# A change to a kernel

A Trainium2 kernel in Tile. Each change is traced through the code before it is run; then its result is given, and at the end why.

## The inputs

From the reference program:

~~~python
D_MODEL = 2048
BATCH = 1
SEQ = 256
DEPTH = 2
GRID_W = 64
CTX_LEN = 256
N_MIXERS = 2
N_LRU = (DEPTH + 1) // 2
N_ATT = DEPTH // 2
LRU_WIDTH = D_MODEL
LRU_BLOCKS = 16
LRU_BLOCK = LRU_WIDTH // LRU_BLOCKS
LRU_C = 8.0
CONV_W = 4
CONV_PAD = (2, 1)
ATT_HEAD_DIM = 64
ATT_HEADS = D_MODEL // (2 * ATT_HEAD_DIM)
ATT_V_DIM = 2 * ATT_HEAD_DIM
ATT_WIDTH = ATT_HEADS * ATT_V_DIM
ROPE_FREQS = ATT_HEAD_DIM // 4
ROPE_BASE = 10000.0
Q_BLOCK = 128
EPS = 1e-6
D_MIX = D_MODEL
SGU_WIDTH = D_MIX // 2
SGU_GROUPS = 8
SGU_GROUP_DIM = SGU_WIDTH // SGU_GROUPS
CHUNK = 128
ATTN_WIDTH = D_MIX - SGU_WIDTH
HEAD_DIM = 128
N_Q_HEADS = ATTN_WIDTH // HEAD_DIM
N_KV_HEADS = 2
KV_WIDTH = N_KV_HEADS * HEAD_DIM
ROPE_THETA = 10000.0
SPLIT_POINTS = (
    SGU_WIDTH,
    2 * SGU_WIDTH,
    3 * SGU_WIDTH,
    3 * SGU_WIDTH + ATTN_WIDTH,
    3 * SGU_WIDTH + ATTN_WIDTH + KV_WIDTH,
    3 * SGU_WIDTH + ATTN_WIDTH + 2 * KV_WIDTH,
)
KV_START = SPLIT_POINTS[3]
def setup_inputs(seed=0):
    out = dict(first_inputs(seed))
    for name, value in second_inputs(seed + 1).items():
        if name != "x":
            out[name + "_2"] = value
    return out
def setup_inputs(seed=0):
    import zlib
    import numpy as np
    out = dict(_drawn_inputs(seed))
    spreads = {}
    factors = {'lru_conv_b': 2.991,
     'lru_gate_b': 8.0,
     'att_q_norm': 8.0,
     'att_k_norm': 8.0,
     'att_lambda': 8.0,
     'att_subln': 5.278,
     'ctx_2': 6.038,
     'norm_w_2': 8.0,
     'b_mod_2': 7.638,
     'b_sgu_2': 8.0,
     'v_norm_w_2': 8.0,
     'q_norm_w_2': 8.0,
     'k_norm_w_2': 8.0}
    for name, (base, spread) in spreads.items():
        noise = np.random.default_rng([zlib.crc32(name.encode()), seed]).standard_normal(out[name].shape)
        drawn = base * np.exp(spread * noise) if base else spread * noise
        out[name] = __import__('jax').numpy.asarray(drawn.astype(out[name].dtype))
    for name, factor in factors.items():
        out[name] = (out[name] * factor).astype(out[name].dtype)
    return out
~~~

## The kernel

This version passes the check below. Parts that the changes do not touch are left out, as marked.

~~~python
import math
from contextlib import ExitStack
import numpy as np
import concourse.bass as bass
import concourse.tile as tile
from concourse import mybir
from concourse._compat import with_exitstack
F32 = mybir.dt.float32
F32R = mybir.dt.float32r
AF = mybir.ActivationFunctionType
ALU = mybir.AluOpType
AX = mybir.AxisListType
PSUM = bass.MemoryType.PSUM
DRAM = bass.MemoryType.DRAM
P = 128
D = 2048
KT = D // P
T = 512
CTX = slice(0, 256)
LAT = slice(256, 512)
EPS = 1e-6
# ... lines 22 to 27 stand in the diff
    def __init__(self, ctx, tc, a, out):
        self.ctx, self.tc, self.nc, self.a, self.out = ctx, tc, tc.nc, a, out
        pool = lambda name, **k: ctx.enter_context(tc.tile_pool(name=name, **k))
        self.const = pool("const", bufs=1)
        self.act = pool("act", bufs=KT)
        self.wp = pool("wp", bufs=1)
        self.msc = pool("msc", bufs=1)
        self.dram = pool("dram", bufs=1, space=DRAM)
        self.pacc = pool("pacc", bufs=4, space=PSUM)
        self.paux = pool("paux", bufs=3, space=PSUM)
        self.pmod = pool("pmod", bufs=1, space=PSUM)
        self.n = 0
        self.xd = self.dram.tile([4, P, 4, T], F32, tag="xd", name="xd")
        self.modv, self.ab = {}, {}
        self.raw0, self.nraw, self.acc, self.ahead = None, 0, None, None
        self.clock, self.bg = 0.0, []
        self.mq, self.rate, self.credit = iter(()), 0.0, 0.0
    def nm(self, s):
        self.n += 1
        return f"{s}_{self.n}"
    def mm(self, out, x, y, start, stop):
# ... lines 49 to 52 left out
        self.clock += max(n, 64) / 2400.0 * (1 if x.dtype == F32R else 4)
    def tr(self, out, x):
        self.nc.tensor.transpose(out, x, self.ident)
        self.clock += 0.11
    def spawn(self, gen, delay=0.0):
        self.bg.append([self.clock + delay, gen])
    def step(self):
        for e in list(self.bg):
            if e[0] <= self.clock:
                dt = next(e[1], None)
                if dt is None:
                    self.bg.remove(e)
                else:
                    e[0] = self.clock + dt
    def drain(self, until=lambda: False):
        while self.bg and not until():
            self.clock = max(self.clock, min(e[0] for e in self.bg))
            self.step()
    def hp(self, off=2500):
        return self.tc.high_priority(offset=off)
    def aux(self):
        return self.paux.tile([P, 512], F32, tag="aux", name=self.nm("aux"))
    def more_raw(self, pool):
        self.raw0 = lambda: pool.tile([P, 2, 512], F32, tag="raw0", name=self.nm("raw0"), bufs=8)
    def raw(self):
        if self.raw0 is not None:
            self.nraw += 1
            if self.nraw % 15 < 8:
                return self.raw0()
        return self.wp.tile([P, 2, 512], F32, tag="raw", name=self.nm("raw"), bufs=self.RB)
    def consts(self):
# ... lines 84 to 89 left out
        rows = [
# ... lines 91 to 96 left out
        rt = self.wp.tile([P, 4, P], F32, tag="whi", name="rows", bufs=self.WB)
        for i, srcs in enumerate(rows):
            r = 0
            for x in srcs:
                v = x.rearrange("r (t p) -> (r t) p", p=P) if x.shape[1] != P else x
                nr = v.shape[0]
                nc.sync.dma_start(out=rt[r:r + nr, i], in_=v)
# ... lines 104 to 116 left out
        self.sc = []
        for b in range(2):
            t = c.tile([P, KT, 32], F32, name=f"sc{b}")
            nc.gpsimd.memset(t, 0.0)
            self.sc.append(t)
        self.vec = []
        for i in range(4):
            ps = self.aux()
            self.tr(ps[:, :P], rt[:, i])
            vt = c.tile([P, P], F32, name=f"vec{i}")
            nc.vector.tensor_copy(vt, ps[:, :P])
            self.vec.append(vt)
            if i == 0:
                th = c.tile([P, 64], F32, name="thc")
                nc.scalar.activation(th, vt[:, 0:64], AF.Tanh, scale=0.5)
                nc.vector.tensor_scalar(th, th, 0.5, 0.5, op0=ALU.mult, op1=ALU.add)
                for b in range(2):
                    for j in range(2):
                        o = 32 * b + 16 * j
                        nc.vector.tensor_tensor(self.sc[b][:, :, j], vt[:, o:o + 16], th[:, o:o + 16], op=ALU.mult)
                yield
        v0, v1, v2, v3 = self.vec
        self.normg = [v0[:, 64 + 16 * l:80 + 16 * l] for l in range(4)]
        self.modb = [v1[:, 0:48], v1[:, 48:96], v2[:, 0:48], v2[:, 48:96]]
        self.lam = v1[:, 96:128]
        self.convb = v2[:, 96:112]
        self.vnw = [v2[:, 112 + 8 * l:120 + 8 * l] for l in range(2)]
        self.convw = [v3[:, 16 * j:16 * j + 16] for j in range(4)]
        self.gateb = v3[:, 64:128]
        for l in range(4):
            self.modv[l] = c.tile([P, 48, 2], F32, name=f"modv{l}")
            self.ab[l] = c.tile([P, KT, 2], F32, name=f"amul{l}")
    def mod_w(self, l):
        return self.a["mod_w"][l] if l < 2 else self.a["w_mod_2"][l - 2]
    def mod_mm(self, ps, sc, rt, start, stop):
# ... lines 152 to 180 stand in the diff
        ps = self.pmod.tile([P, 512], F32, tag="mod", name=self.nm("mod"))
        for kt in range(KT):
            rt = []
            for h in range(2):
                x = self.raw()
                c0 = part * D + 1024 * h
                nc.sync.dma_start(out=x.rearrange("p g n -> p (g n)"), in_=W[kt * P:(kt + 1) * P, c0:c0 + 1024])
                rt += [x[:, 0], x[:, 1]]
            self.mod_mm(ps, [sc[:, kt, :]] * 4, rt, kt == 0, kt == KT - 1)
            if kt < KT - 1:
                yield
        ms = self.msc.tile([P, 512], F32, tag="ms", name=self.nm("ms"))
        with self.hp():
            nc.scalar.activation(ms, ps, AF.Copy)
        yield "pause"
        p2 = self.pmod.tile([P, 512], F32, tag="mod", name=self.nm("mod"))
        for j in range(4):
            self.tr(p2[:, j * P:(j + 1) * P], ms[:, j * P:(j + 1) * P])
        k = 16 * part
        mv = self.modv[l][:, k:k + 16, :]
        with self.hp(300000):
            for c in range(2):
                nc.vector.tensor_tensor(
                    mv[:, :, c].rearrange("p (g j) -> p g j", j=4),
                    p2.rearrange("p (j g r) -> p r g j", g=4, r=32)[:, c],
                    self.modb[l][:, k:k + 16].rearrange("p (g j) -> p g j", j=4), op=ALU.add)
        if part == 1:
            nc.vector.scalar_tensor_tensor(
                self.ab[l], mv, 1.0, self.normg[l].unsqueeze(2).to_broadcast([P, 16, 2]),
                op0=ALU.add, op1=ALU.mult)
        yield
    def mod_half(self, l, part, h):
        nc = self.nc
        W, sc = self.mod_w(l), self.sc[l // 2]
        ps = self.pmod.tile([P, 512], F32, tag="mod", name=self.nm("mod"))
        for kt in range(0, KT, 2):
            rt = []
            for i in range(2):
                x = self.raw()
                c0 = part * D + 1024 * h
                nc.sync.dma_start(out=x.rearrange("p g n -> p (g n)"),
                                  in_=W[(kt + i) * P:(kt + i + 1) * P, c0:c0 + 1024])
                rt += [x[:, 0], x[:, 1]]
            self.mod_mm(ps, [sc[:, kt + i // 2, :] for i in range(4)], rt, kt == 0, kt == KT - 2)
            yield
        ms = self.msc.tile([P, 512], F32, tag="ms", name=self.nm("ms"))
        with self.hp():
            nc.scalar.activation(ms, ps, AF.Copy)
        yield "pause"
        p2 = self.pmod.tile([P, 512], F32, tag="mod", name=self.nm("mod"))
        for j in range(4):
            self.tr(p2[:, j * P:(j + 1) * P], ms[:, j * P:(j + 1) * P])
        k = 16 * part + 8 * h
        pv = p2.rearrange("p (j i g r) -> p r i g j", j=4, g=2, r=32)
        with self.hp(300000):
            for c in range(2):
                mv = self.modv[l][:, k:k + 8, c].rearrange("p (g j) -> p g j", j=4)
                nc.vector.tensor_tensor(
                    mv, pv[:, c, 0], self.modb[l][:, k:k + 8].rearrange("p (g j) -> p g j", j=4), op=ALU.add)
                nc.vector.tensor_tensor(mv, mv, pv[:, c, 1], op=ALU.add)
        yield
    def mod_dve(self, pool, l, part, conds=(0, 1), half=(0, 1)):
        self.more_raw(pool)
        nc = self.nc
        W, sc = self.mod_w(l), self.sc[l // 2]
        for h in half:
            acc = pool.tile([P, 2, 1024], F32, tag="macc", name=self.nm("macc"))
            xs = []
            for kt in range(KT + AHEAD):
                if kt < KT:
                    x = self.raw().rearrange("p g n -> p (g n)")
                    c0 = part * D + 1024 * h
# ... lines 253 to 265 left out
            ps = self.pmod.tile([P, 512], F32, tag="mod", name=self.nm("mod"))
# ... lines 267 to 275 left out
            p2 = self.pmod.tile([P, 512], F32, tag="mod", name=self.nm("mod"))
# ... lines 277 to 287 left out
    def mod_queue(self, parts, ticks, n):
        def gen():
            for p in parts:
                yield from p
        self.mq, self.rate, self.credit = gen(), n / ticks, 0.0
# ... lines 293 to 299 left out
        for _ in range(n):
            next(self.mq, None)
    def mod_flush(self):
        for _ in self.mq:
            pass
    def shift(self, l, kt, cond):
# ... lines 306 to 308 left out
    def scale(self, l, kt, cond):
# ... lines 310 to 314 left out
    def rows(self, W, kt, c0):
        rt = self.raw()
        self.nc.sync.dma_start(
            out=rt, in_=W[kt * P:(kt + 2) * P, c0:c0 + 512].rearrange("(k p) n -> p k n", p=P))
        return [rt[:, 0], rt[:, 1]]
    def weights(self, W, kc, c0):
        rt, self.ahead = self.ahead, None
        if rt is None:
            rt = self.rows(W, 4 * kc, c0) + self.rows(W, 4 * kc + 2, c0)
# ... lines 324 to 329 left out
    def gemm(self, W, c0, outs, acts, order=(0, 1, 2, 3), pre=None, spare=0):
        ps = [self.aux() if i < spare else self.pacc.tile([P, 512], F32, tag="acc", name=self.nm("acc"))
              for i in range(len(outs))]
        n = 0
        for kc in order:
            if pre is not None:
                pre(kc)
            ws = self.weights(W, kc, c0)
            for i in range(4):
                ah, al = acts(4 * kc + i)
                if pre is None and i == 0:
                    self.tick()
                wh, wl = next(ws)
                for p, o in zip(ps, outs):
                    if o[0] == "cm":
                        _, j, lo, hi = o
                        s = slice(j * P, (j + 1) * P)
                        trip = [(wh[:, s], ah[:, lo:hi]), (wh[:, s], al[:, lo:hi]), (wl[:, s], ah[:, lo:hi])]
                        dst = p[:, :hi - lo]
                    else:
                        s = slice(o[1] * P, (o[1] + 1) * P)
                        trip = [(ah[:, s], wh), (ah[:, s], wl), (al[:, s], wh)]
                        dst = p
                    for q, (x, y) in enumerate(trip):
                        self.mm(dst, x, y, n == 0 and q == 0, n == 15 and q == 2)
                    self.step()
                n += 1
        return ps
    def new_act(self):
        return (self.act.tile([P, T], F32R, tag="ah", name=self.nm("ah")),
                self.act.tile([P, T], F32R, tag="al", name=self.nm("al")))
    def to_acts(self, zs, s):
        cache = {}
        def get(kt):
            if kt not in cache:
                self.drain(lambda: zs[kt] is not None)
                zh, zl = self.new_act()
                self.split(zh[:, s], zl[:, s], zs[kt])
                cache[kt] = zh, zl
            return cache[kt]
        return get
    def square_in(self, pool, x):
        nc = self.nc
        if self.acc is None:
            self.acc = pool.tile([P, T], F32, tag="sqacc", name=self.nm("sqacc"))
            nc.scalar.activation(self.acc, x, AF.Square)
        else:
            s = pool.tile([P, T], F32, tag="sq", name=self.nm("sq"), bufs=4)
            nc.scalar.activation(s, x, AF.Square)
            nc.vector.tensor_tensor(self.acc, self.acc, s, op=ALU.add)
    def rstd_bcast(self, pool, ss):
        with self.hp(200000):
            r = self.rsqrt(pool, ss, 4, 1.0 / D, EPS)
        self.fill(FILL[1])
        p2 = self.aux()
        for t in range(4):
            self.mm(p2[:, t * P:(t + 1) * P], r[:, t:t + 1].to_broadcast([P, P]), self.ident, True, True)
        return p2
    def rstd(self, pool):
        self.fill(FILL[0])
        ps = self.aux()
        for t in range(4):
            self.mm(ps[:, t:t + 1], self.acc[:, t * P:(t + 1) * P], self.ones[:, 0:1], True, True)
        self.acc = None
        rb = self.rstd_bcast(pool, ps[:, 0:4])
        self.fill(FILL[2])
        return rb
    def rsqrt(self, pool, src, n, mul, add):
        nc = self.nc
        v = pool.tile([P, n], F32, tag=f"rs{n}", name=self.nm("rs"), bufs=3)
        nc.vector.tensor_scalar(v, src, mul, add, op0=ALU.mult, op1=ALU.add)
# ... lines 401 to 407 stand in the diff
        first = k < 2
        with self.hp(200000 if first else 0):
# ... lines 410 to 421 stand in the diff
    def x_tile(self, pool):
        return pool.tile([P, 4, T], F32, tag="x", name=self.nm("x"), bufs=4)
    def load_tokens(self, src, tt, col0, xs):
        nc = self.nc
        for q in range(4):
            if q % 2 == 0:
                rt = self.raw().rearrange("p k n -> p (k n)")
                nc.sync.dma_start(out=rt, in_=src[tt * P:(tt + 1) * P, q * 512:q * 512 + 1024])
            ps = self.aux()
            for j in range(4):
                k = 4 * (q % 2) + j
                self.tr(ps[:, j * P:(j + 1) * P], rt[:, k * P:(k + 1) * P])
            dst = xs[q][:, :, col0:col0 + P]
            pv = ps.rearrange("p (k n) -> p k n", n=P)
            if q % 2:
                nc.vector.tensor_copy(dst, pv)
            else:
                nc.scalar.activation(dst, pv, AF.Copy)
            yield 0.5
    def spill(self, xs, s, queue):
        for g in range(4):
            queue.dma_start(out=self.xd[g, :, :, s], in_=xs[g][:, :, s])
    def unspill(self, x, g, s):
        (self.nc.sync if g > 1 else self.nc.scalar).dma_start(out=x[:, :, s], in_=self.xd[g, :, :, s])
    def next_acts(self, l, xp, xs, spill, mods, W, c0):
        self.ahead = self.rows(W, 0, c0) + self.rows(W, 2, c0)
        self.mod_flush()
        self.mod_queue(*mods)
        rb = self.rstd(xp)
        acts = [self.modulate(xp, l, k, xs[k // 4][:, k % 4], rb) for k in range(KT)]
        self.spill(xs, spill, self.nc.scalar)
        self.raw0 = None
        return lambda kt: acts[kt]
    def w_out(self, l, W, ps, acts, xs, order, s, fin):
        nc = self.nc
        sp = (0, 2) if s.start == 0 else (2,) if l == 1 else ()
        for g in range(4):
            if g < 3:
                self.unspill(xs[g + 1], g + 1, s)
            if g:
                ps = self.gemm(W, g * 512, self.cm(s), acts, order, spare=3 if g in sp else 0)
            with self.hp(200000 if g == 3 else 2500):
                for j in (3, 0, 1, 2) if g in sp else range(4):
                    k = 4 * g + j
                    x = xs[g][:, j]
                    for cond, cs in ((1, CTX), (0, LAT)):
                        if cs.start < s.start:
                            continue
                        po = ps[j][:, cs.start - s.start:cs.stop - s.start]
                        nc.vector.scalar_tensor_tensor(x[:, cs], po, self.gate(l, k, cond), x[:, cs],
                                                       op0=ALU.mult, op1=ALU.add)
                    fin(k)
    @staticmethod
    def cm(s):
        return [("cm", j, s.start, s.stop) for j in range(4)]
    def lru_consts(self, pool):
        nc = self.nc
        t = [pool.tile([P, 32], F32, name=f"lc{i}") for i in range(6)]
        e, z, z2, acc, sp, m = t
        nc.vector.tensor_scalar(m, self.lam, -1.0, None, op0=ALU.mult)
        nc.vector.tensor_tensor(e, self.lam, m, op=ALU.min)
        nc.gpsimd.tensor_tensor(z, self.ebase, e, op=ALU.pow)
        nc.vector.tensor_scalar(e, z, 2.0, None, op0=ALU.add)
        nc.vector.reciprocal(e, e)
        nc.vector.tensor_tensor(z, z, e, op=ALU.mult)
        nc.vector.tensor_tensor(z2, z, z, op=ALU.mult)
        nc.vector.memset(acc, 0.0)
        for k in range(9, 0, -1):
            nc.vector.scalar_tensor_tensor(acc, acc, 1.0 / (2 * k + 1), z2, op0=ALU.add, op1=ALU.mult)
        nc.vector.scalar_tensor_tensor(acc, acc, 1.0, z, op0=ALU.add, op1=ALU.mult)
        nc.vector.tensor_scalar(m, m, 0.0, None, op0=ALU.max)
        nc.vector.scalar_tensor_tensor(sp, acc, 2.0, m, op0=ALU.mult, op1=ALU.add)
        self.sp_a = pool.tile([P, 32], F32, name="sp_a")
        nc.vector.tensor_scalar(self.sp_a, sp, -4.0, None, op0=ALU.mult)
        self.sp_t = pool.tile([P, 32], F32, name="sp_t")
        nc.vector.tensor_scalar(self.sp_t, sp, 2.0, None, op0=ALU.mult)
        self.hgb = pool.tile([P, 64], F32, name="hgb")
        nc.vector.tensor_scalar(self.hgb, self.gateb, 0.5, None, op0=ALU.mult)
    def layer0(self):
# ... lines 501 to 520 stand in the diff
                sq = xp.tile([P, 1024], F32, tag="sq0", name=self.nm("sq"))
                nc.scalar.activation(sq, rt, AF.Square, accum_out=ss[:, tt, q:q + 1])
                for h in range(2):
                    ps = self.aux()
                    for j in range(4):
                        self.tr(ps[:, j * P:(j + 1) * P], rt[:, (4 * h + j) * P:(4 * h + j + 1) * P])
                    nc.vector.tensor_copy(xs[2 * q + h][:, :, tt * P:(tt + 1) * P],
# ... lines 528 to 587 stand in the diff
        gw, xcs, bufs = {}, {}, {}
        def evac(j):
            with self.hp():
                nc.scalar.activation(us[j][:, :, 2:258], ps[j].rearrange("p (s t) -> p s t", s=2), AF.Copy)
        def conv(j):
            kt = 4 * g + j
            u = us[j]
            xc = lp.tile([P, T], F32, tag="xc", name=self.nm("xc"), bufs=2)
            xc2 = xc.rearrange("p (s t) -> p s t", s=2)
            with self.hp():
# ... lines 598 to 602 left out
                xh = lp.tile([P, T], F32R, tag="xch", name=self.nm("xch"), bufs=2)
                xl = lp.tile([P, T], F32R, tag="xcl", name=self.nm("xcl"), bufs=1)
                self.split(xh, xl, xc)
                nc.vector.tensor_scalar(xc, xc, 0.5, None, op0=ALU.mult)
            xcs[j] = xc, xh, xl
        def begin(jp):
            rt = self.raw().rearrange("p a (b n e) -> p (a b) n e", b=2, e=P)
            for dg in range(4):
                n = 4 * g + 2 * jp
                nc.sync.dma_start(out=rt[:, dg], in_=gsrc[:, dg, n:n + 2, :])
            for jj in range(2):
                gh = lp.tile([P, 4, P], F32R, tag="gh", name=self.nm("gh"), bufs=2)
                gl = lp.tile([P, 4, P], F32R, tag="gl", name=self.nm("gl"), bufs=2)
                self.split(gh, gl, rt[:, :, jj])
                gw[2 * jp + jj] = gh, gl
            bufs[jp] = [[lp.tile([P, 2, T], F32, tag=f"{s}{d}", name=self.nm(s)) for d in range(2)]
                        for s in ("at", "th", "bx")]
        def gates(j, d):
            jp, jj = divmod(j, 2)
            gh, gl = gw[j]
            at, th, bx = bufs[jp]
            xc, xh, xl = xcs[j]
            kt = 4 * g + j
            tg = []
            for gi in range(2):
                i = 2 * d + gi
                pg = self.aux()
# ... lines 630 to 633 left out
                t = lp.tile([P, T], F32, tag="tg", name=self.nm("tg"), bufs=2)
                with self.hp():
                    nc.scalar.activation(t, pg, AF.Tanh, bias=self.hgb[:, b:b + 1], scale=0.5)
                tg.append(t)
            q = slice(16 * d + kt, 16 * d + kt + 1)
            nc.scalar.activation(at[d][:, jj], tg[0], AF.Exp, bias=self.sp_a[:, q], scale=self.sp_a[:, q])
            nc.scalar.activation(th[d][:, jj], tg[0], AF.Tanh, bias=self.sp_t[:, q], scale=self.sp_t[:, q])
            nc.vector.scalar_tensor_tensor(bx[d][:, jj], tg[1], 1.0, xc, op0=ALU.add, op1=ALU.mult)
        def scans(jp):
            at, th, bx = bufs[jp]
            for d in range(2):
                nc.scalar.activation(th[d], th[d], AF.Sqrt)
                nc.vector.scalar_tensor_tensor(th[d], at[d], 1.0, th[d], op0=ALU.add, op1=ALU.mult)
# ... lines 647 to 653 stand in the diff
                nc.vector.tensor_tensor_scan(hb[:, 255::-1], A[:, 255::-1], B[:, 255::-1], 0.0,
                                             op0=ALU.mult, op1=ALU.add)
                nc.vector.tensor_tensor_scan(hb[:, 511:255:-1], A[:, 511:255:-1], B[:, 511:255:-1], hb[:, 0:1],
                                             op0=ALU.mult, op1=ALU.add)
# ... lines 658 to 664 stand in the diff
        yield 7.0
        for jp in range(2):
            for jj in range(2):
                for d in range(2):
                    gates(2 * jp + jj, d)
                    yield 2.0
                if jp == 0:
                    conv(2 + jj)
            scans(jp)
# ... lines 674 to 680 left out
    def rope_consts(self, pool, name, g, nf, mul):
# ... lines 682 to 687 left out
        if mul != 1.0:
            nc.vector.tensor_scalar(g, g, mul, None, op0=ALU.mult)
# ... lines 690 to 698 left out
    def normrope(self, pool, ps, n, gd, rc, t, out, late=0):
# ... lines 700 to 702 left out
        with self.hp():
            nc.scalar.activation(out, ps, AF.Copy)
        with self.hp(-late):
# ... lines 706 to 708 left out
            ss = pool.tile([P, ng], F32, tag=f"ss{ng}", name=self.nm("ss"), bufs=4)
            nc.vector.tensor_reduce(ss, grp(sq), axis=AX.X, op=ALU.add)
            r = self.rsqrt(pool, ss, ng, 1.0 / gd, EPS)
            nc.vector.tensor_tensor(grp(out), grp(out), r.unsqueeze(2).to_broadcast([P, ng, gd]), op=ALU.mult)
            if t < 2:
                nc.vector.tensor_tensor(grp(out), grp(out), g.unsqueeze(1).to_broadcast([P, ng, gd]), op=ALU.mult)
# ... lines 715 to 719 left out
            for h in range(2):
                nc.vector.tensor_tensor(v5(sq)[:, :, :, h], v5(out)[:, :, :, 1 - h],
                                        sv[:, :, h].unsqueeze(1).to_broadcast([P, ng, 2, f]), op=ALU.mult)
# ... lines 723 to 726 left out
        ps = self.aux()
# ... lines 728 to 735 left out
    def silu2(self, dst, ps):
        with self.hp():
            self.nc.scalar.activation(dst, ps, AF.Tanh, scale=0.5)
            self.nc.vector.scalar_tensor_tensor(dst, dst, 1.0, ps, op0=ALU.add, op1=ALU.mult)
    def layer1(self, acts):
        nc, a, tc = self.nc, self.a, self.tc
        W, Wo = a["att_w_in"][0], a["att_w_out"][0]
        lam_init = 0.8 - 0.6 * math.exp(-0.3)
        with tc.tile_pool(name="l1", bufs=1, reuse_waits="tile") as lp:
            qc = self.rope_consts(lp, "rope1", self.bcast(lp, "qg", a["att_q_norm"][0]), 16, 64 ** -0.5)
            kc = self.rope_consts(lp, "rope1", self.bcast(lp, "kg", a["att_k_norm"][0]), 16, 1.0)
# ... lines 747 to 759 left out
            zs, zdone = [None] * KT, [None] * KT
# ... lines 761 to 763 left out
            def kvq(g, W):
                c0 = 512 * g
                kr, vs, qr = [], [], []
                ps = self.gemm(WIN, 2048 + c0, tm, acts)
                self.drain(lambda: not g or "k" in flags[g - 1])
# ... lines 769 to 773 left out
                self.drain(lambda: not g or "c" in flags[g - 1])
# ... lines 775 to 785 left out
            def gate(g):
                sg = []
                for p in self.gemm(W, 6144 + 512 * g, self.cm(LAT), acts):
                    x = lp.tile([P, 256], F32, tag="sg", name=self.nm("sg"), bufs=4)
# ... lines 790 to 806 left out
            self.drain(lambda: zdone[11] is not None)
            gate(3)
            acts = self.to_acts(zdone, LAT)
            ps = self.gemm(Wo, 0, self.cm(LAT), acts)
            self.drain()
        with tc.tile_pool(name="x2", bufs=1, reuse_waits="tile") as xp:
            xs = [self.x_tile(xp) for _ in range(4)]
# ... lines 814 to 819 left out
            def fin(k):
                if k == 4:
                    self.drain()
# ... lines 823 to 829 left out
    def diff_group(self, lp, h0, kr, qr, vs, zs, flags, W):
        nc = self.nc
        kq, at, ex = {}, {}, {}
# ... lines 833 to 865 left out
        def B(j, qt):
            if qt == 0:
                at[j] = (lp.tile([P, 4, 256], F32R, tag="ath", name=self.nm("ath")),
# ... lines 869 to 884 left out
        def norm():
# ... lines 886 to 896 left out
            for j in range(4):
                rb = self.aux()[:, :256]
# ... lines 899 to 935 left out
        nc.scalar.activation(t, t, AF.Tanh, scale=GELU_C)
        nc.vector.scalar_tensor_tensor(t, t, 1.0, x, op0=ALU.add, op1=ALU.mult)
        return t
    def layer2(self, l, acts):
        nc, a, tc = self.nc, self.a, self.tc
        li = l - 2
        full = l == 2
        W, Wo = a["w_in_2"][li], a["w_out_2"][li]
        tl = [0, 1, 2, 3] if full else [2, 3]
        s = slice(0, T) if full else LAT
        N = s.stop - s.start
        cm, tm = self.cm(s), [("tm", t) for t in tl]
        order = (2, 3, 0, 1)
        with tc.tile_pool(name=f"l{l}", bufs=1, reuse_waits="tile") as lp:
            zs = [lp.tile([P, N], F32, tag="z", name=self.nm("z"), bufs=KT) for _ in range(KT)]
            zdone = [None] * KT
            with tc.tile_pool(name=f"l{l}a", bufs=1, reuse_waits="tile") as ap:
                qc = self.rope_consts(ap, "rope2", self.bcast(ap, self.nm("qg"), a["q_norm_w_2"][li]), 32, 128 ** -0.5)
                kc = self.rope_consts(ap, "rope2", self.bcast(ap, self.nm("kg"), a["k_norm_w_2"][li]), 32, 1.0)
# ... lines 955 to 972 left out
                for h in range(2):
# ... lines 974 to 980 left out
                    self.drain()
# ... lines 982 to 985 left out
                self.drain()
            with tc.tile_pool(name=f"l{l}s", bufs=1, reuse_waits="tile") as sp:
# ... lines 988 to 1000 left out
                for h in range(2):
# ... lines 1002 to 1005 left out
                    for p in self.gemm(W, 1024 + 512 * h, tm, acts):
# ... lines 1007 to 1010 left out
                        ss = sp.tile([P, 4], F32, tag="vss", name=self.nm("vss"), bufs=3)
# ... lines 1012 to 1022 left out
                    self.drain(lambda: len(done) == 4)
# ... lines 1024 to 1028 left out
                self.drain()
                acts = self.to_acts(zdone, s)
                ps = self.gemm(Wo, 0, cm, acts, order, spare=3 if full else 0)
        with tc.tile_pool(name=f"x{l + 1}", bufs=1, reuse_waits="tile") as xp:
            xs = [self.x_tile(xp) for _ in range(4)]
# ... lines 1034 to 1042 left out
            self.drain()
# ... lines 1044 to 1061 left out
    def gqa_group(self, ap, tl, kt, qr, vs, h, zs, zdone):
        nc = self.nc
        W = 1.2
        N = P * len(tl)
# ... lines 1066 to 1068 left out
        qt, at, ex, po = {}, {}, {}, {}
# ... lines 1070 to 1092 left out
        def B(u):
            j, i = units[u]
            nk = 4 if tl[i] >= 2 else 2
            if i % 2 == 0:
                at[j, i // 2] = tuple(ap.tile([P, 4, 256], F32R, tag=t, name=self.nm(t), bufs=1)[:, :nk]
# ... lines 1098 to 1102 left out
        def C(u):
            j, i = units[u]
            half = i // 2
# ... lines 1106 to 1179 left out
def kernel(**inputs):
# ... lines 1181 to 1188 left out
    outs = [nc.dram_tensor(f"out_{i}_dram", shape, mybir.dt.from_np(np.dtype(dt)), kind="ExternalOutput").ap()
# ... lines 1190 to 1194 left out
~~~

## The check

Each version is built for the chip and then run in the instruction-level simulator with its race detector on. The run must end, and the outputs must be finite and agree with the reference within bounds. A version can fail by a data race, a semaphore race, a deadlock, NaN or inf, wrong values, a read of memory that it has not written, or a refusal by the build. The simulator fills memory that was never written with NaN and refuses most reads of bytes that still belong to an earlier tile. Tile gives a tile its slot at its first write; tiles of one tag take their slots in the order in which the code first writes them, while other ready work may be reordered; a deadlock over slots is found when the kernel is built.

## Change 1, to the kernel above

~~~diff
--- before.py
+++ after.py
@@ -22,6 +22,7 @@
 GELU_C = math.sqrt(2.0 / math.pi)
 AHEAD = 3
 FILL = 5, 2, 2
+STEP = 1.2
 class Net:
     WB = 4
     RB = 7
@@ -152,29 +153,40 @@
         for g in range(4):
             self.nc.tensor.matmul(ps[32 * g:32 * g + 32, :], sc[g], rt[g], start=start, stop=stop)
         self.clock += 0.9
-    def mod_chunk(self, l, ch, ps):
-        nc = self.nc
-        W, sc = self.mod_w(l), self.sc[l // 2]
+    def rows_product(self, W, c0, vec, m, dst):
+        nc = self.nc
+        if m < 32:
+            ps = self.aux()
+            nc.vector.memset(ps, 0.0)
+        else:
+            ps = self.pmod.tile([P, 512], F32, tag="mod", name=self.nm("mod"))
         for kc in range(4):
-            rt = self.rows(W, 4 * kc, ch * 512) + self.rows(W, 4 * kc + 2, ch * 512)
-            self.mod_mm(ps, [sc[:, 4 * kc + g, :] for g in range(4)], rt, kc == 0, kc == 3)
-            yield
+            rt = self.rows(W, 4 * kc, c0) + self.rows(W, 4 * kc + 2, c0)
+            for g in range(4):
+                nc.tensor.matmul(ps[32 * g:32 * g + m, :], vec(4 * kc + g), rt[g], start=kc == 0, stop=kc == 3)
+            self.clock += 0.9
+            yield 1.0
         ms = self.msc.tile([P, 512], F32, tag="ms", name=self.nm("ms"))
         with self.hp():
             nc.scalar.activation(ms, ps, AF.Copy)
-        yield
+        yield 1.0
         p2 = self.aux()
         for j in range(4):
             self.mm(p2[:, 2 * j:2 * j + 2], ms[:, j * P:(j + 1) * P], self.sel, True, True)
+        with self.hp():
+            dst(p2[:, 0:8].rearrange("p (j c) -> p j c", c=2))
+    def mod_chunk(self, l, ch):
+        nc = self.nc
         mv = self.modv[l][:, 4 * ch:4 * ch + 4, :]
-        nc.vector.tensor_tensor(
-            mv, p2[:, 0:8].rearrange("p (j c) -> p j c", c=2),
-            self.modb[l][:, 4 * ch:4 * ch + 4].unsqueeze(2).to_broadcast([P, 4, 2]), op=ALU.add)
-        if 4 <= ch < 8:
-            k = 4 * (ch - 4)
-            nc.vector.scalar_tensor_tensor(
-                self.ab[l][:, k:k + 4, :], mv, 1.0,
-                self.normg[l][:, k:k + 4].unsqueeze(2).to_broadcast([P, 4, 2]), op0=ALU.add, op1=ALU.mult)
+        def dst(sums):
+            nc.vector.tensor_tensor(
+                mv, sums, self.modb[l][:, 4 * ch:4 * ch + 4].unsqueeze(2).to_broadcast([P, 4, 2]), op=ALU.add)
+            if 4 <= ch < 8:
+                k = 4 * (ch - 4)
+                nc.vector.scalar_tensor_tensor(
+                    self.ab[l][:, k:k + 4, :], mv, 1.0,
+                    self.normg[l][:, k:k + 4].unsqueeze(2).to_broadcast([P, 4, 2]), op0=ALU.add, op1=ALU.mult)
+        yield from self.rows_product(self.mod_w(l), 512 * ch, lambda k: self.sc[l // 2][:, k, :], 32, dst)
     def mod_part(self, l, part):
         nc = self.nc
         W, sc = self.mod_w(l), self.sc[l // 2]
@@ -401,7 +413,7 @@
         r = pool.tile([P, n], F32, tag=f"rr{n}", name=self.nm("rr"), bufs=3)
         nc.gpsimd.tensor_tensor(r, v, self.epow[:, :n], op=ALU.pow)
         return r
-    def modulate(self, pool, l, k, x, rb):
+    def modulate(self, pool, l, k, x, rb, shift=True):
         nc = self.nc
         ah, al = self.new_act()
         t = pool.tile([P, T], F32, tag="ht", name=self.nm("ht"), bufs=3)
@@ -410,12 +422,15 @@
             nc.vector.tensor_tensor(t, x, rb, op=ALU.mult)
             for cond, s in ((1, CTX), (0, LAT)):
                 mul, add = self.scale(l, k, cond), self.shift(l, k, cond)
-                if first:
+                if not shift:
+                    nc.scalar.activation(ah[:, s], t[:, s], AF.Copy, scale=mul)
+                    nc.vector.tensor_scalar(t[:, s], t[:, s], mul, None, op0=ALU.mult)
+                elif first:
                     nc.scalar.activation(ah[:, s], t[:, s], AF.Identity, bias=add, scale=mul)
                     nc.vector.tensor_scalar(t[:, s], t[:, s], mul, add, op0=ALU.mult, op1=ALU.add)
                 else:
                     nc.scalar.activation(t[:, s], t[:, s], AF.Identity, bias=add, scale=mul)
-            if not first:
+            if shift and not first:
                 nc.scalar.activation(ah, t, AF.Copy)
             nc.vector.tensor_tensor(al, t, ah.bitcast(F32), op=ALU.subtract)
         return ah, al
@@ -501,20 +516,71 @@
         nc, a, tc = self.nc, self.a, self.tc
         W, Wo = a["lru_w_in"][0], a["lru_w_out"][0]
         ALL = slice(0, T)
+        with tc.tile_pool(name="l0o", bufs=1, reuse_waits="tile") as op:
+            acts = self.layer0_start(op, W, ALL)
+            zs, zdone = [None] * KT, [None] * KT
+            with tc.tile_pool(name="l0", bufs=1, reuse_waits="tile") as lp:
+                self.lru_consts(lp)
+                self.mod_queue([self.mod_part(0, 2), self.mod_part(1, 1), self.mod_half(1, 0, 0)], 27, 46)
+                def finish(g, ts):
+                    for j, t in enumerate(ts):
+                        kt = 4 * g + j
+                        nc.vector.scalar_tensor_tensor(zs[kt], zs[kt], 0.5, t, op0=ALU.mult, op1=ALU.mult)
+                        zdone[kt] = zs[kt]
+                def group0():
+                    yield from self.late_shift(op, W, 0, self.up, lambda u: u[:, :, 2:258])
+                    yield from self.lru_group(op, lp, 0, None, zs)
+                    yield from self.late_shift(op, W, 2048, self.sg, lambda t: t.rearrange("p (s t) -> p s t", s=2))
+                    ts = []
+                    for j in range(4):
+                        t = lp.tile([P, T], F32, tag=("tg", "xc")[j // 2], name=self.nm("tg"), bufs=2)
+                        self.silu2(t, self.sg[j])
+                        ts.append(t)
+                    finish(0, ts)
+                self.spawn(group0())
+                for g in range(1, 4):
+                    ps = self.gemm(W, g * 512, self.cm(ALL), acts)
+                    self.drain()
+                    self.spawn(self.lru_group(op, lp, g, ps, zs), 0.0)
+                    self.step()
+                    ps2 = self.gemm(W, 2048 + g * 512, self.cm(ALL), acts)
+                    self.drain()
+                    ts = []
+                    for j in range(4):
+                        t = lp.tile([P, T], F32, tag=("tg", "xc")[j // 2], name=self.nm("tg"), bufs=2)
+                        self.silu2(t, ps2[j])
+                        ts.append(t)
+                    finish(g, ts)
+                acts = self.to_acts(zdone, ALL)
+                ps = self.gemm(Wo, 0, self.cm(ALL), acts, spare=3)
+        with tc.tile_pool(name="x1", bufs=1, reuse_waits="tile") as xp:
+            xs = [self.x_tile(xp) for _ in range(4)]
+            self.unspill(xs[0], 0, ALL)
+            self.mod_flush()
+            self.mod_queue([self.mod_dve(xp, 1, 0, half=(1,)), self.mod_dve(xp, 1, 2, (0,))], 11, 54)
+            self.w_out(0, Wo, ps, acts, xs, (0, 1, 2, 3), ALL,
+                       lambda k: self.square_in(xp, xs[k // 4][:, k % 4]))
+            return self.next_acts(1, xp, xs, LAT, ([self.mod_part(*p) for p in ((2, 1), (2, 0))], 70, 30),
+                                  a["att_w_in"][0], 2048)
+    def layer0_start(self, op, W, ALL):
+        nc, a, tc = self.nc, self.a, self.tc
+        self.up = []
+        for i in range(4):
+            u = op.tile([P, 2, 259], F32, name=f"upad{i}")
+            nc.gpsimd.memset(u, 0.0)
+            self.up.append(u)
         with tc.tile_pool(name="x0", bufs=1, reuse_waits="tile") as xp:
             xs = [self.x_tile(xp) for _ in range(4)]
             consts = self.consts()
             next(consts)
-            self.more_raw(xp)
             rts = []
             for src in (a["ctx"][0], a["x"][0]):
                 for tt in range(2):
                     for q in range(2):
-                        rt = self.raw0().rearrange("p k n -> p (k n)")
+                        rt = self.raw().rearrange("p k n -> p (k n)")
                         nc.sync.dma_start(out=rt, in_=src[tt * P:(tt + 1) * P, q * 1024:q * 1024 + 1024])
                         rts.append(rt)
             next(consts)
-            self.nraw = 7
             ss = xp.tile([P, 4, 2], F32, name="ss0")
             for i, rt in enumerate(rts):
                 tt, q = divmod(i, 2)
@@ -528,60 +594,50 @@
                                           ps.rearrange("p (k n) -> p k n", n=P))
             next(consts, None)
             nc.vector.tensor_tensor(ss[:, :, 0], ss[:, :, 0], ss[:, :, 1], op=ALU.add)
-            rb = self.rstd_bcast(xp, ss[:, :, 0])
-            acts = []
-            def mods():
+            rb = xp.tile([P, T], F32, name="rb")
+            nc.vector.tensor_copy(rb, self.rstd_bcast(xp, ss[:, :, 0]))
+            def mods(shift, acts, ready):
                 for kc in range(4):
-                    ps = self.pmod.tile([P, 512], F32, tag="mod", name=self.nm("mod")), self.aux()
-                    yield from self.mod_chunk(0, 4 + kc, ps[0])
-                    yield from self.mod_chunk(0, kc, ps[1])
+                    yield from self.mod_chunk(0, kc if shift else 4 + kc)
+                    while not ready(kc):
+                        yield 1.0
                     for k in range(4 * kc, 4 * kc + 4):
-                        acts.append(self.modulate(xp, 0, k, xs[kc][:, k % 4], rb))
-                    yield
-            bg = mods()
+                        acts.append(self.modulate(xp, 0, k, xs[kc][:, k % 4], rb, shift))
+                    yield 1.0
+            plain, full, at = [], [], [0]
+            bg = mods(False, plain, lambda kc: True)
             def pre(kc):
-                while len(acts) < 4 * kc + 4:
+                while len(plain) < 4 * kc + 4:
                     next(bg)
-                self.bg = [[0.0, (0.0 for _ in bg)]]
-            ps = self.gemm(W, 0, self.cm(ALL), acts.__getitem__, pre=pre)
-            self.bg, self.raw0 = [], None
+                self.bg = [[self.clock, bg]]
+            def pre2(kc):
+                at[0] = kc
+                if kc == 0:
+                    self.spawn(mods(True, full, lambda kc: at[0] > kc))
+            for j, p in enumerate(self.gemm(W, 0, self.cm(ALL), plain.__getitem__, pre=pre)):
+                with self.hp():
+                    nc.scalar.activation(self.up[j][:, :, 2:258], p.rearrange("p (s t) -> p s t", s=2), AF.Copy)
+            self.sg = []
+            for p in self.gemm(W, 2048, self.cm(ALL), plain.__getitem__, pre=pre2):
+                t = op.tile([P, T], F32, tag="z", name=self.nm("sg"), bufs=KT)
+                with self.hp():
+                    nc.scalar.activation(t, p, AF.Copy)
+                self.sg.append(t)
+            at[0] = 4
+            self.drain()
             self.spill(xs, ALL, nc.sync)
-        acts = acts.__getitem__
-        with tc.tile_pool(name="l0", bufs=1, reuse_waits="tile") as lp:
-            self.lru_consts(lp)
-            self.up = []
-            for i in range(4):
-                u = lp.tile([P, 2, 259], F32, name=f"upad{i}")
-                nc.gpsimd.memset(u, 0.0)
-                self.up.append(u)
-            zs, zdone = [None] * KT, [None] * KT
-            self.mod_queue([self.mod_part(0, 2), self.mod_part(1, 1), self.mod_half(1, 0, 0)], 31, 46)
-            for g in range(4):
-                if g:
-                    ps = self.gemm(W, g * 512, self.cm(ALL), acts)
-                self.spawn(self.lru_group(lp, g, ps, zs), 0.0)
-                self.step()
-                ps2 = self.gemm(W, 2048 + g * 512, self.cm(ALL), acts)
-                self.drain(lambda: zs[4 * g + 3] is not None)
-                for j in range(4):
-                    kt = 4 * g + j
-                    t = lp.tile([P, T], F32, tag=("tg", "xc")[j // 2], name=self.nm("tg"), bufs=2)
-                    self.silu2(t, ps2[j])
-                    nc.vector.scalar_tensor_tensor(zs[kt], zs[kt], 0.5, t, op0=ALU.mult, op1=ALU.mult)
-                    zdone[kt] = zs[kt]
-            self.drain()
-            acts = self.to_acts(zdone, ALL)
-            ps = self.gemm(Wo, 0, self.cm(ALL), acts, spare=3)
-        with tc.tile_pool(name="x1", bufs=1, reuse_waits="tile") as xp:
-            xs = [self.x_tile(xp) for _ in range(4)]
-            self.unspill(xs[0], 0, ALL)
-            self.mod_flush()
-            self.mod_queue([self.mod_dve(xp, 1, 0, half=(1,)), self.mod_dve(xp, 1, 2, (0,))], 11, 54)
-            self.w_out(0, Wo, ps, acts, xs, (0, 1, 2, 3), ALL,
-                       lambda k: self.square_in(xp, xs[k // 4][:, k % 4]))
-            return self.next_acts(1, xp, xs, LAT, ([self.mod_part(*p) for p in ((2, 1), (2, 0))], 70, 30),
-                                  a["att_w_in"][0], 2048)
-    def lru_group(self, lp, g, ps, zs):
+        return full.__getitem__
+    def late_shift(self, pool, W, c0, ts, view):
+        nc = self.nc
+        b = pool.tile([P, 4, 2], F32, name=self.nm("lb"))
+        yield from self.rows_product(W, c0, lambda k: self.modv[0][:, k, :], 2,
+                                     lambda sums: nc.vector.tensor_copy(b, sums))
+        for j in range(4):
+            v = view(ts[j])
+            for s in range(2):
+                nc.scalar.activation(v[:, s], v[:, s], AF.Identity, bias=b[:, j, 1 - s:2 - s])
+        yield 2.0
+    def lru_group(self, op, lp, g, ps, zs):
         nc, a = self.nc, self.a
         gsrc = a["lru_gate_w"][0].rearrange("d g n c e -> c (d g) n e")
         us = [self.up[j] for j in range(4)]
@@ -647,7 +703,7 @@
                 nc.vector.tensor_tensor(bx[d], bx[d], th[d], op=ALU.mult)
             for jj in range(2):
                 kt = 4 * g + 2 * jp + jj
-                z = lp.tile([P, T], F32, tag="z", name=self.nm("z"), bufs=KT)
+                z = op.tile([P, T], F32, tag="z", name=self.nm("z"), bufs=KT)
                 nc.vector.tensor_tensor_scan(z, at[0][:, jj], bx[0][:, jj], 0.0, op0=ALU.mult, op1=ALU.add)
                 hb = bx[0][:, jj]
                 A, B = at[1][:, jj], bx[1][:, jj]
@@ -658,7 +714,8 @@
                 nc.vector.tensor_tensor(z, z, hb, op=ALU.add)
                 zs[kt] = z
         for j in range(4):
-            evac(j)
+            if ps is not None:
+                evac(j)
             if j < 2:
                 conv(j)
         begin(0)
~~~

### Trace

1. Hunks in order.
 - `STEP = 1.2`: a constant; no printed use.
 - `rows_product`: takes over from `mod_chunk`. `ps` is a `pmod` tile for m=32, or an `aux` tile memset to zero for m=2. It also uses `ms` (msc, one slot), `p2` (aux) and raw tiles. `mod_chunk` becomes a caller.
 - `modulate(shift=True)`: a branch without the additive part.
 - `layer0`: a new outer pool `l0o` holds four `upad` tiles and tag `z` (16 slots); group 0 becomes a background task.
 - `layer0_start`: the eight token tiles come from `raw` (RB=7); `rb` is in SBUF; there are 16 plain and 16 full activations, and `self.sg` takes tag `z`.
 - `late_shift`: two small `lb` tiles, and in-place ACT adds on `up` and `sg`.
 - `lru_group`: `z` from `op`; `evac` is skipped when ps is None.

2. Algebra. A plain activation is x·rstd·scale. The missing term is Wᵀ·shift, one value per output channel and condition. `late_shift` uses `self.modv[0][:, k, :]`, k=0..15. Those entries are written by `mod_chunk(0, kc)`, kc=0..3, into `4*ch:4*ch+4`, so 0..15. All four calls sit in `mods(True, ...)`, which `self.drain()` finishes before `group0` is spawned. The body of `shift` is left out, but parts 0 and 1 fit its use.

3. Condition index. vec(k) is [P,2], so output row 32g+c is condition c. `sel` is applied as before, giving p2 column 2j+c. `b[:, j, 1 - s:2 - s]` gives s=0 (tokens 0..255, CTX) condition 1, matching `((1, CTX), (0, LAT))`. For `up` the view is `u[:, :, 2:258]`, so the padding columns 0,1 and 258 stay zero, as the convolution needs.

4. Are rows 32g+2..32g+31 of `ps` read unwritten for m=2? ACT copies all 128 partitions. `nc.vector.memset(ps, 0.0)` writes them as fp32, legal in PSUM. The Trainium skill's PSUM page says a first matmul clears bits, not data, so zeros survive and the matmuls overwrite rows 0 and 1. The four accumulations lie in four quadrants, each starting at kc=0, so none clears another's bits. Rows 2..31 contribute 0 whatever finite value `sel` has there. Tile orders memset, PE and ACT on the bank. The operands are F32 on both sides.

5. Generators. `step` removes a task whose yield is None. `rows_product` yields 1.0, `late_shift` 2.0, and `lru_group` 7.0 and 2.0 in the printed lines; all are numbers. `pre(0)` calls `next(bg)` until plain has 4 entries, then puts bg in the list. By `pre(3)` it has reached 16. A leftover last yield ends harmlessly in the same gemm. `next(bg)` cannot meet an exhausted generator, since it is called only while plain is short.

6. Activation slots: `ah` and `al` have 16 each, and 32 are now made. Plain fills all of them. Could full[0] need a slot whose last reader depends on full[0]? `ready(kc)` is `at[0] > kc`, so full[0..3] are emitted when the second gemm enters kc=1, after plain[0..3] were last read. Middle: full[8..11] follow kc=2's reads. Last: `at[0] = 4` and the drain emit full[12..15]. No reader of plain needs full. That closes.

7. Eight raw tiles in seven slots. The rts[7] DMA waits for the release of rts[0], whose readers are later in the code: one Square and eight transposes. They need `ss`, `sq`, `ident`, aux slots and `xs`, none of which comes from rts[7] or a later raw tile. The slot wait therefore has no cycle; the DMA is placed after those readers. Previously `raw0` had eight slots, so the cost is time. Removing `self.nraw = 7` only alters which of two tags later loads take in x1, x2 and x3, whose tiles are consumed a few iterations on.

8. `ms` has one slot, shared by the queue's `mod_part` and background `late_shift`, among others. Suppose mod_part has written ms1 and paused, then late_shift writes ms2. ms2 waits for ms1's transposes. Those need the `mod` slot, released by the ACT copy that made ms1. `late_shift` uses aux, not `pmod`, so it holds no `mod` slot that they need. The other way round, ms3 waits for the four `sel` products, which need one of three aux slots. The late `ps` is already evacuated, and the other aux users finish on their own. The slots alone give no cycle. In `mods`, m=32 takes `pmod`, but `self.mq` is empty then.

9. The `z` tag: 4 sg + 16 z = 20 tiles in 16 slots. Group 2 ends with 16 used. Group 3's four need sg slots, last read in group 0's `silu2`. `self.drain()` after the g=1 gemm forces that code out earlier. `silu2` reads sg twice, after the late shift. That closes too.

10. Group 0 and `up`. `evac` of group 1 rewrites `up`; it is spawned only after group 0 is drained, and Tile orders the accesses. The first `self.step()` emits all four evacuations before ps2 claims the four `acc` slots. `ts` uses tg,tg,xc,xc with two slots each, so four live tiles fit. `finish` multiplies zs by 0.5·t, as before.

11. Operand legality. `AF.Copy` with a [P,1] `scale=mul` is an ordinary scale operand; bias stays immediate. t is read by ACT before DVE overwrites it, ordered by Tile, and `al = t - ah` still captures the rounding. `rb` is copied out of PSUM before use; it is [P,512] on both sides.

12. Space. The x0 phase has upad 8.1 KiB, z 32, x 32, sq0 4, ht 6 and rb 2: about 84 KiB. The l0 phase has z 32, upad 8.1, xc/xch/xcl 10, gh/gl 8, at/th/bx 24, tg 4 and about 1.3 of constants: about 87.4, grown only by two `lb` tiles. The x1 phase, unchanged, already needs x 32, raw0 32, macc 8, sqacc and sq 10 and ht 6: 88. The new peaks stay under that one.

13. Lifetimes. `full` lives in `self.act`, so closing x0 is safe. `to_acts` splits every z during the Wo gemm, before `l0o` closes. The queue's 27 ticks match seven gemms of four, and `mod_flush` covers a remainder.

14. Weighing. No fault was followed to an end. The riskiest new access is the full-bank ACT read of the two-row product, closed by `nc.vector.memset(ps, 0.0)`. Next are the slot waits of steps 7 and 8, which have no cycle in the printed lines. Some doubt stays with left-out lines in `consts`, `shift` and `weights`. The forecast is a pass.

Verdict before the run: it passes the check (chance of passing: 82 in 100).

### Result

The version passed the check.

## Why change 1 passed

A near version deadlocked:

~~~text
DeadlockException: Deadlock detected!
Tile mod_332_1536 (needed by I-1537, InstMemset from kernel.py::160) is waiting for a slot of tag 'mod' of pool 'pmod' (bufs=1); all of that tag's slots are held by mod_324_1515.
Tile raw_342_1586 (needed by I-1587, InstDMACopy from kernel.py::327) is waiting for a slot of tag 'raw' of pool 'wp' (bufs=7); all of that tag's slots are held by raw_333_1538, raw_334_1540, raw_335_1552, raw_336_1554, raw_339_1570, raw_340_1572, raw_341_1584.
If the tiles on a line above must be live at the same time, raise bufs= for their tag or give some of them another tag.
  line 1246, in kernel: with tile.TileContext(nc) as tc:
~~~

From that version to this one:

~~~diff
--- before.py
+++ after.py
@@ -156,7 +156,9 @@
     def rows_product(self, W, c0, vec, m, dst):
         nc = self.nc
-        ps = self.pmod.tile([P, 512], F32, tag="mod", name=self.nm("mod"))
         if m < 32:
+            ps = self.aux()
             nc.vector.memset(ps, 0.0)
+        else:
+            ps = self.pmod.tile([P, 512], F32, tag="mod", name=self.nm("mod"))
         for kc in range(4):
             rt = self.rows(W, 4 * kc, c0) + self.rows(W, 4 * kc + 2, c0)
~~~

The easiest break is `late_shift`, which runs inside `group0` while the mod queue is active. `mod_part` opens one `mod` tile, then keeps it over yields while it loads `raw` tiles for kt 0 to 15. In the near version, `rows_product` also took a tile of tag `mod`, in a pool with `bufs=1`. The message shows its `InstMemset` waiting for `mod_332_1536` while `mod_324_1515` holds the slot.

`mod_324_1515` is likely the queue's tile. Its release needs the remaining products and the ACT copy, hence more `raw` tiles. All seven `raw` slots are held, and a DMA waits for `raw_342_1586`. Some held tiles, likely `raw_333_1538` and `raw_334_1540`, feed products into the unplaced `mod_332`, so they cannot be released: a cycle.

`ps = self.aux()` for `m < 32` breaks it. The late product can take one of three `aux` slots and free its raw tiles without the queue's tile finishing. The m=32 callers keep `pmod`, but they run in `layer0_start`, where `self.mq` is still `iter(())`. The rule is from the message and the task's slot rule: a slot is taken at first write and freed only after its users.

On a chip. No chip run of this version is shown, and a pass in the simulator leaves that open.

The trace in hindsight. The forecast was right. Step 8 decided it with "`late_shift` uses aux, not `pmod`", but only for a paused `mod_part`. It did not trace an open accumulation that still needs `raw` tiles, which is the cycle in the message.

Step 13 is false in "The queue's 27 ticks match seven gemms of four": six gemms in the loop plus the `Wo` gemm give 7 × 4 = 28 ticks. This is only pacing.

The pass settles, for this build and run, the doubts over eight `raw` loads in seven slots, the shared `ms` slot, 20 tiles in 16 `z` slots and the space sums. The left-out lines of `shift`, `sel` and the tick code were assumed to fit; the values agreed with the reference.

To carry over. When a background task starts a product beside a queued one, check whether both need a single-slot accumulator tag while sharing an input-tile pool, since the waiting product's inputs can use up the slots that the open one needs to finish.
